# Second half of the expert FFN: spreading the gate weighting and the sort, taking the last two expert blocks out of the sort, and one PSUM accumulation for the whole value pass

A Trainium2 kernel in Tile, reviewed for correctness before it was run.

## The reference

~~~python
import jax, jax.numpy as jnp
from jax import lax
import numpy as np
D_MODEL = 2048
BATCH = 1
SEQ = 256
DEPTH = 1
CHUNK = 64
Q_BLOCK = 128
D_CONV = D_MODEL // 2
CONV_GROUPS = 8
CONV_K = 3
QK_NOPE = 128
QK_ROPE = 64
V_HEAD = 128
MLA_HEADS = (D_MODEL // 2) // V_HEAD
D_ATTN_OUT = MLA_HEADS * V_HEAD
Q_LORA = D_MODEL // 4
KV_LORA = D_MODEL // 4
ROPE_THETA = 10000.0
D_MIX = D_CONV + D_ATTN_OUT
IN_SPLIT_SIZES = (D_CONV, D_CONV, D_CONV, Q_LORA, KV_LORA, QK_ROPE)
IN_COLS = sum(IN_SPLIT_SIZES)
PEER_HEADS = 8
PEER_N_KEYS = 128
PEER_N_EXPERTS = PEER_N_KEYS * PEER_N_KEYS
PEER_QDIM = 256
PEER_TOPK = 16
PEER_TOKEN_BLOCK = 128
N_MOD = 6
EPS = 1e-6
NEG_INF = -1e30
kernel_name = 'hybrid_conv_mla_peer_adaln_block'
def rms_norm(x, g):
    x32 = x.astype(jnp.float32)
    y = x32 * lax.rsqrt(jnp.mean(x32 * x32, axis=-1, keepdims=True) + EPS)
    return (y * g.astype(jnp.float32)).astype(x.dtype)
def group_rms_norm(x, g, n_groups):
    shp = x.shape
    xg = x.reshape(shp[:-1] + (n_groups, shp[-1] // n_groups)).astype(jnp.float32)
    y = xg * lax.rsqrt(jnp.mean(xg * xg, axis=-1, keepdims=True) + EPS)
    return (y.reshape(shp) * g.astype(jnp.float32)).astype(x.dtype)
def rope_tables(seq, dim):
    inv = 1.0 / (ROPE_THETA ** (jnp.arange(0, dim, 2, dtype=jnp.float32) / dim))
    ang = jnp.arange(seq, dtype=jnp.float32)[:, None] * inv[None, :]
    return jnp.cos(ang), jnp.sin(ang)
def apply_rope(x, cos, sin):
    x32 = x.astype(jnp.float32)
    x1, x2 = jnp.split(x32, 2, axis=-1)
    out = jnp.concatenate([x1 * cos - x2 * sin, x2 * cos + x1 * sin], axis=-1)
    return out.astype(x.dtype)
def short_conv_mixer(b_gate, c_gate, h, conv_w):
    z = c_gate * h
    seq = z.shape[1]
    zp = jnp.pad(z, ((0, 0), (CONV_K - 1, 0), (0, 0)))
    y = conv_w[0] * zp[:, 0:seq]
    for k in range(1, CONV_K):
        y = y + conv_w[k] * zp[:, k:k + seq]
    return b_gate * y
def mla_attention(q_lat, kv_lat, k_rope_raw, g_q_lat, w_uq, g_kv_lat, w_ukv):
    bsz, seq, _ = q_lat.shape
    q = (rms_norm(q_lat, g_q_lat) @ w_uq).reshape(bsz, seq, MLA_HEADS, QK_NOPE + QK_ROPE)
    q_nope, q_rope = q[..., :QK_NOPE], q[..., QK_NOPE:]
    kv = (rms_norm(kv_lat, g_kv_lat) @ w_ukv).reshape(bsz, seq, MLA_HEADS, QK_NOPE + V_HEAD)
    k_nope, v = kv[..., :QK_NOPE], kv[..., QK_NOPE:]
    cos, sin = rope_tables(seq, QK_ROPE)
    q_rope = apply_rope(q_rope, cos[None, :, None, :], sin[None, :, None, :])
    k_rope = apply_rope(k_rope_raw, cos[None], sin[None])
    scale = (QK_NOPE + QK_ROPE) ** -0.5
    chunk_id = jnp.arange(seq) // CHUNK
    outs = []
    for blk in range(seq // Q_BLOCK):
        q0, q1 = blk * Q_BLOCK, (blk + 1) * Q_BLOCK
        s = (jnp.einsum('bqhd,bkhd->bhqk', q_nope[:, q0:q1], k_nope[:, :q1])
             + jnp.einsum('bqhr,bkr->bhqk', q_rope[:, q0:q1], k_rope[:, :q1])).astype(jnp.float32) * scale
        mask = chunk_id[None, :q1] <= chunk_id[q0:q1, None]
        s = jnp.where(mask, s, NEG_INF)
        p = jax.nn.softmax(s, axis=-1).astype(v.dtype)
        outs.append(jnp.einsum('bhqk,bkhd->bqhd', p, v[:, :q1]))
    o = jnp.concatenate(outs, axis=1)
    return o.reshape(bsz, seq, D_ATTN_OUT)
def peer_ffn(h, w_q, sub_keys, u_tab, v_tab):
    bsz, seq, d = h.shape
    q = (h @ w_q).reshape(bsz, seq, PEER_HEADS, 2, PEER_QDIM // 2)
    scores = jnp.einsum('bshpd,hpnd->bshpn', q, sub_keys).astype(jnp.float32)
    top_v, top_i = lax.top_k(scores, PEER_TOPK)
    cand = top_v[..., 0, :, None] + top_v[..., 1, None, :]
    cand = cand.reshape(bsz, seq, PEER_HEADS, PEER_TOPK * PEER_TOPK)
    best_v, best_i = lax.top_k(cand, PEER_TOPK)
    i1 = jnp.take_along_axis(top_i[..., 0, :], best_i // PEER_TOPK, axis=-1)
    i2 = jnp.take_along_axis(top_i[..., 1, :], best_i % PEER_TOPK, axis=-1)
    expert = i1 * PEER_N_KEYS + i2
    gate = jax.nn.softmax(best_v, axis=-1).astype(h.dtype)
    n_sel = PEER_HEADS * PEER_TOPK
    n_blk = (bsz * seq) // PEER_TOKEN_BLOCK
    hb = h.reshape(n_blk, PEER_TOKEN_BLOCK, d)
    eb = expert.reshape(n_blk, PEER_TOKEN_BLOCK, n_sel)
    gb = gate.reshape(n_blk, PEER_TOKEN_BLOCK, n_sel)
    def token_block(args):
        hx, ids, g = args
        u = u_tab[ids]
        a = jnp.einsum('td,tnd->tn', hx, u)
        act = jax.nn.gelu(a, approximate=False) * g
        return jnp.einsum('tn,tnd->td', act, v_tab[ids])
    out = lax.map(token_block, (hb, eb, gb))
    return out.reshape(bsz, seq, d)
def setup_inputs(seed: int = 0) -> dict:
    key = jax.random.key(seed)
    ks = jax.random.split(key, 20)
    f32 = jnp.float32
    nrm = lambda k, shape, s: jax.random.normal(k, shape, f32) * s
    gain = lambda k, shape: 1.0 + 0.02 * jax.random.normal(k, shape, f32)
    L = DEPTH
    return {
        'x': jax.random.normal(ks[0], (BATCH, SEQ, D_MODEL), f32),
        'c': jax.random.normal(ks[1], (BATCH, D_MODEL), f32),
        'w_ada': nrm(ks[2], (L, D_MODEL, N_MOD * D_MODEL), 0.5 * D_MODEL ** -0.5),
        'b_ada': nrm(ks[3], (L, N_MOD * D_MODEL), 0.02),
        'g_norm_mix': gain(ks[4], (L, D_MODEL)),
        'w_in': nrm(ks[5], (L, D_MODEL, IN_COLS), D_MODEL ** -0.5),
        'conv_w': nrm(ks[6], (L, CONV_K, D_CONV), CONV_K ** -0.5),
        'g_q_lat': gain(ks[7], (L, Q_LORA)),
        'w_uq': nrm(ks[8], (L, Q_LORA, MLA_HEADS * (QK_NOPE + QK_ROPE)), Q_LORA ** -0.5),
        'g_kv_lat': gain(ks[9], (L, KV_LORA)),
        'w_ukv': nrm(ks[10], (L, KV_LORA, MLA_HEADS * (QK_NOPE + V_HEAD)), KV_LORA ** -0.5),
        'g_out_conv': gain(ks[11], (L, D_CONV)),
        'g_out_attn': gain(ks[12], (L, D_ATTN_OUT)),
        'w_out': nrm(ks[13], (L, D_MIX, D_MODEL), D_MIX ** -0.5),
        'g_norm_ffn': gain(ks[14], (L, D_MODEL)),
        'peer_w_q': nrm(ks[15], (L, D_MODEL, PEER_HEADS * PEER_QDIM), D_MODEL ** -0.5),
        'peer_sub_keys': nrm(ks[16], (L, PEER_HEADS, 2, PEER_N_KEYS, PEER_QDIM // 2), (PEER_QDIM // 2) ** -0.5),
        'peer_u': nrm(ks[17], (L, PEER_N_EXPERTS, D_MODEL), D_MODEL ** -0.5),
        'peer_v': nrm(ks[18], (L, PEER_N_EXPERTS, D_MODEL), PEER_HEADS ** -0.5),
        'g_final': gain(ks[19], (D_MODEL,)),
    }
def reference(x, c, w_ada, b_ada, g_norm_mix, w_in, conv_w, g_q_lat, w_uq, g_kv_lat, w_ukv,
              g_out_conv, g_out_attn, w_out, g_norm_ffn, peer_w_q, peer_sub_keys, peer_u, peer_v, g_final):
    split_at = np.cumsum(IN_SPLIT_SIZES)[:-1].tolist()
    c_act = jax.nn.silu(c)
    for l in range(DEPTH):
        mod = c_act @ w_ada[l] + b_ada[l]
        sh_m, sc_m, gt_m, sh_f, sc_f, gt_f = [m[:, None, :] for m in jnp.split(mod, N_MOD, axis=-1)]
        h = rms_norm(x, g_norm_mix[l]) * (1 + sc_m) + sh_m
        proj = h @ w_in[l]
        b_g, c_g, h_c, q_lat, kv_lat, k_rope_raw = jnp.split(proj, split_at, axis=-1)
        conv_out = short_conv_mixer(b_g, c_g, h_c, conv_w[l])
        attn_out = mla_attention(q_lat, kv_lat, k_rope_raw, g_q_lat[l], w_uq[l],
                                 g_kv_lat[l], w_ukv[l])
        merged = jnp.concatenate([group_rms_norm(conv_out, g_out_conv[l], CONV_GROUPS),
                                  group_rms_norm(attn_out, g_out_attn[l], MLA_HEADS)], axis=-1)
        x = x + gt_m * (merged @ w_out[l])
        h2 = rms_norm(x, g_norm_ffn[l]) * (1 + sc_f) + sh_f
        x = x + gt_f * peer_ffn(h2, peer_w_q[l], peer_sub_keys[l], peer_u[l], peer_v[l])
    return rms_norm(x, g_final)
_drawn_inputs = setup_inputs
def setup_inputs(seed=0):
    import zlib
    import numpy as np
    out = dict(_drawn_inputs(seed))
    spreads = {}
    factors = {'g_norm_mix': 6.227,
     'g_q_lat': 8.0,
     'g_kv_lat': 8.0,
     'g_out_conv': 53.746,
     'g_out_attn': 21.419,
     'g_norm_ffn': 24.758,
     'g_final': 24.733}
    for name, (base, spread) in spreads.items():
        noise = np.random.default_rng([zlib.crc32(name.encode()), seed]).standard_normal(out[name].shape)
        drawn = base * np.exp(spread * noise) if base else spread * noise
        out[name] = __import__('jax').numpy.asarray(drawn.astype(out[name].dtype))
    for name, factor in factors.items():
        out[name] = (out[name] * factor).astype(out[name].dtype)
    return out
~~~

## The kernel before

This version passed the check below.

Parts that the change does not touch are left out, as marked.

~~~python
from contextlib import ExitStack
import numpy as np
import concourse.bass as bass
import concourse.tile as tile
from concourse import mybir
from concourse._compat import with_exitstack
F32 = mybir.dt.float32
F32R = mybir.dt.float32r
BF = mybir.dt.bfloat16
U32 = mybir.dt.uint32
I32 = mybir.dt.int32
AF = mybir.ActivationFunctionType
ALU = mybir.AluOpType
AX = mybir.AxisListType
PSUM = bass.MemoryType.PSUM
DRAM = bass.MemoryType.DRAM
D = 2048
T = 256
NC_ = D // 128
EPS = 1e-6
NEG = -1e30
HEADS = 8
PHEADS = 8
TOPK = 16
NBLK = 128
UPART = 64
WRAW = 3
ARBUFS = 0
S2BUFS = 7
SIDE = 3.3
HPP = 60
HPU = 100
HPV = 0
T0_TO = 81
T1_FROM = 28
T1_TO = 111
SORT_SIDE = 3.0
ADA_STEPS = (3, 3, 2)
ADA_LAST = (0, 1, 1)
PACE = (48 - sum(ADA_LAST)) / 43.0
ADA_PE = (2, 3, 6, 7, 10, 13)
ABLK = 8
TB = 16
VEC = {}
_off = 0
for _n, _w in (("c", 16), ("b_ada", 80), ("g_norm_mix", 16), ("g_norm_ffn", 16), ("conv_w", 24),
               ("g_q_lat", 4), ("g_kv_lat", 4), ("g_out_conv", 8), ("g_out_attn", 8)):
    VEC[_n] = _off
    _off += _w
NVEC = _off
class Halves:
    def __init__(self, parts):
        self.parts = parts
    def __getitem__(self, key):
        return self.parts[key[1] // 8][:, key[1] % 8]
def AGENDA(attend, conv_norm):
    return {
        3: [lambda: attend(0, 0)],
        5: [lambda: attend(1, 0)],
        7: [lambda: attend(1, 2)],
        9: [lambda: attend(0, 4)],
        11: [lambda: attend(1, 4)],
        13: [lambda: attend(1, 6)],
        15: [lambda: conv_norm(0, 4, "cn0")],
        17: [lambda: conv_norm(4, 2, "cn1")],
    }
@with_exitstack
def hybrid_block_kernel(
    ctx: ExitStack,
    tc: tile.TileContext,
    xT: bass.AP,
    vecs: bass.AP,
    w_ada: bass.AP,
    w_ada01: bass.AP,
    w_in: bass.AP,
    w_in0: bass.AP,
    w_uq: bass.AP,
    w_ukv: bass.AP,
    w_out: bass.AP,
    w_q: bass.AP,
    keys: bass.AP,
    peer_u: bass.AP,
    peer_v: bass.AP,
    b_gtf: bass.AP,
    g_final: bass.AP,
    c_rope: bass.AP,
    c_mask: bass.AP,
    c_mats: bass.AP,
    out: bass.AP,
):
    nc = tc.nc
    V, S, PE = nc.vector, nc.scalar, nc.tensor
    cst = ctx.enter_context(tc.tile_pool(name="cst", bufs=1))
    wp = ctx.enter_context(tc.tile_pool(name="wp", bufs=2))
    psp = ctx.enter_context(tc.tile_pool(name="psp", bufs=8, space=PSUM))
    drp = ctx.enter_context(tc.tile_pool(name="drp", bufs=1, space=DRAM))
    gd = drp.tile([T // TB, 128, 128, TB], F32, name="gd")
    xd = drp.tile([2, 128, 2048], F32, name="xd")
    actd = drp.tile([NBLK * 128, T], F32, name="actd")
    def ps_tile(name):
        return psp.tile([128, 512], F32, tag="ps", name=name)
    ident = cst.tile([128, 128], F32, name="ident")
    ones = cst.tile([128, 128], F32, name="ones")
    V.memset(ones, 1.0)
    iota = cst.tile([128, 128], F32, name="iota")
    nc.gpsimd.iota(iota, pattern=[[1, 128]], base=0, channel_multiplier=0,
                   allow_small_or_imprecise_dtypes=True)
    pidx = cst.tile([128, 1], F32, name="pidx")
    nc.gpsimd.iota(pidx, pattern=[[0, 1]], base=0, channel_multiplier=1,
                   allow_small_or_imprecise_dtypes=True)
    modc = cst.tile([128, 5, 16], F32, name="modc")
    cact = cst.tile([128, 16], F32, name="cact")
    def load_raw(src, name):
        raw = wp.tile([128, 2048], F32, tag="wraw", name=name, bufs=WRAW)
        nc.sync.dma_start(raw, src)
        return raw
    def load_split(src, name, hp=HPP, alloc=None):
        raw = load_raw(src, "r" + name)
        with tc.high_priority(offset=hp):
            if alloc is not None:
                hi, lo = alloc("h" + name), alloc("l" + name)
            else:
                hi = wp.tile([128, 2048], F32R, tag="whi", name="h" + name)
                lo = wp.tile([128, 2048], F32R, tag="wlo", name="l" + name)
            S.activation(hi, raw, AF.Copy)
            V.tensor_tensor(lo, raw, hi.bitcast(F32), ALU.subtract)
        return hi, lo
    def split_to(src, hi, lo):
        S.activation(hi, src, AF.Copy)
        V.tensor_tensor(lo, src, hi.bitcast(F32), ALU.subtract)
    def mm3(dst, w, rhs, ncx, woff=0, sets=None):
        whi, wlo = w
        rhi, rlo = rhs
        sets = sets or (tuple(range(ncx)),)
        for cs in sets:
            for c in cs:
                sl = slice((woff + c) * 128, (woff + c + 1) * 128)
                PE.matmul(dst, lhsT=whi[:, sl], rhs=rhi[:, c], start=(c == sets[0][0]), stop=False)
                PE.matmul(dst, lhsT=whi[:, sl], rhs=rlo[:, c], start=False, stop=False)
            for c in cs:
                sl = slice((woff + c) * 128, (woff + c + 1) * 128)
                PE.matmul(dst, lhsT=wlo[:, sl], rhs=rhi[:, c], start=False, stop=(c == sets[-1][-1]))
    def rstd_of(pool, tag, ss, n, shape, name, bufs):
        def mk(k):
            return pool.tile(shape, F32, tag=tag, name=f"{name}{k}", bufs=bufs)
# ... lines 146 to 152 left out
        V.scalar_tensor_tensor(r, v, 1.5, r, ALU.add, ALU.mult)
        return r
    def ada_acc(acc, m, k, pool=None):
        if pool is None:
            raw = load_raw(w_ada[m - 2, k], f"ada{m}_{k}")
        else:
            raw = pool.tile([128, 2048], F32, tag="ar", name=f"ada{m}_{k}", bufs=ARBUFS)
            nc.sync.dma_start(raw, w_ada[m - 2, k])
        if k == 0:
            V.tensor_scalar(acc, raw, cact[:, 0:1], None, ALU.mult)
        else:
            V.scalar_tensor_tensor(acc, raw, cact[:, k:k + 1], acc, ALU.mult, ALU.add)
    with tc.tile_pool(name="pre", bufs=1) as pre:
        def s2(name):
            return pre.tile([128, 512], F32, tag="s2", name=name, bufs=S2BUFS)
        def t8(name, dt=F32, shape=(128, 8, 256)):
            return pre.tile(list(shape), dt, tag="t8", name=name, bufs=6)
        vec = pre.tile([128, NVEC], F32, name="vec")
        nc.sync.dma_start(vec, vecs)
        nc.sync.dma_start(ident, c_mats[:, 0])
        perm = pre.tile([128, 128], F32, name="perm")
        zsel = pre.tile([128, 31], F32, name="zsel")
        V.memset(zsel, 0.0)
        V.memset(zsel[:, 15:16], 1.0)
        def vcol(name, i):
            o = VEC[name] + i
            return vec[:, o:o + 1]
        xt = pre.tile([128, 16, 256], F32, name="xt")
        for i in range(2):
            nc.sync.dma_start(xt[:, 8 * i:8 * i + 8], xT[:, 8 * i:8 * i + 8])
        rope_t = pre.tile([128, 2, 256], F32, name="rope_t")
        mask_t = pre.tile([128, 2, 512], F32, name="mask_t")
# ... lines 185 to 190 left out
        def spawn(gen):
            pending.append(gen)
            step(gen)
        def step(gen):
            if next(gen, StopIteration) is StopIteration:
                pending.remove(gen)
        def tick():
            for gen in list(pending):
                step(gen)
        def drain():
            while pending:
                tick()
        def ada_finish(m, acc):
            p = ps_tile(f"adaps{m}")
            for j in range(16):
                PE.matmul(p[:16, :128], lhsT=zsel[:, 15 - j:31 - j], rhs=acc[:, j * 128:(j + 1) * 128],
# ... lines 207 to 212 left out
        def ada_cols(m, c0, src):
# ... lines 214 to 217 left out
            if m in (1, 4):
                g = VEC["g_norm_mix" if m == 1 else "g_norm_ffn"] + c0
                V.scalar_tensor_tensor(dst, dst, 1.0, vec[:, g:g + n], ALU.add, ALU.mult)
        def ada_stream(ms):
            for m in ms:
                acc = t8(f"acc{m}", shape=(128, 2048))
                for k in range(16):
                    ada_acc(acc, m, k, pre if ARBUFS else None)
                    if k == 15:
                        spawn(ada_finish(m, acc))
                    yield
        def small(name, n):
            return pre.tile([128, n], F32, tag="sm", name=name, bufs=6)
# ... lines 231 to 234 left out
        def rstd_cols(ps, k, n, nm):
# ... lines 236 to 242 left out
            V.scalar_tensor_tensor(r, v, 1.5, r, ALU.add, ALU.mult)
            return r
        def rstd_bc(r, cols, nm):
            pb = ps_tile(nm)
            for i, c in enumerate(cols):
                PE.matmul(pb[:, i * 128:(i + 1) * 128], lhsT=r[:, c:c + 1].to_broadcast([128, 128]),
                          rhs=ident, start=True, stop=True)
            return pb
        def big(tag, name, dt=F32R, shape=(128, 16, 256)):
            return cst.tile(list(shape), dt, tag=tag, name=name)
        def shift_split(src, shift, hi, lo):
            S.activation(hi, src, AF.Identity, bias=shift)
            V.scalar_tensor_tensor(lo, src, shift, hi.bitcast(F32), ALU.add, ALU.subtract)
        sacc = s2("sacc")
        for c in range(16):
            sq = s2(f"xsq{c}")
            S.activation(sq[:, :256], xt[:, c], AF.Square)
            if c == 0:
                V.tensor_copy(sacc[:, :256], sq[:, :256])
            else:
                V.tensor_tensor(sacc[:, :256], sacc[:, :256], sq[:, :256], ALU.add)
        pss = ps_tile("xss")
        ss_cols(pss, sacc, 0)
        rb0 = rstd_bc(rstd_cols(pss, 2, D, "n0"), (0, 1), "n0b")
        r0 = pre.tile([128, 256], F32, name="r0")
# ... lines 268 to 270 left out
        def feed(x):
            tick()
            pace[0] += x
            while pace[0] >= 1.0:
                pace[0] -= 1.0
                next(ada, None)
        h = big("T1", "hhi"), big("T2", "hlo")
        NG0 = w_in0.shape[0]
        pin = [ps_tile(f"pin{i}") for i in range(2 * NG0)]
        xsv = {}
        def ada_q(q):
            for m in (1, 0):
                acc = s2(f"acc{m}_{q}")
                prow = ps_tile(f"adarow{m}_{q}")
                for kg in range(4):
                    raw = t8(f"ada{m}_{q}_{kg}", shape=(128, 4, 512))
# ... lines 287 to 320 left out
        krT = pre.tile([128, 256], F32, name="krT")
        kr2 = pre.tile([128, 2, 256], F32, name="kr2")
        V.memset(kr2, 0.0)
        qrT = pre.tile([128, 4, 256], F32, name="qrT")
        ym = big("T3a", "ym", F32, (128, 8, 256))
        def lat_chain(which, gname):
# ... lines 327 to 346 left out
            split_to(lat[:, sl], lathi[:, sl], latlo[:, sl])
        def rope(dst, raw, nm, after=None):
            yield
            sw = ps_tile(nm + "sw")
# ... lines 351 to 447 left out
        ATT_SCALE = float(192 ** -0.5)
        def attend(qt, h0):
            nk = qt + 1
            kv = 128 * nk
            G = 4 // nk
# ... lines 453 to 463 left out
            st = pre.tile([128, 3, 4], F32, tag="st", name=nm + "st", bufs=3)
# ... lines 465 to 525 left out
        for q in range(4):
# ... lines 527 to 555 left out
            if q == 0:
                nc.sync.dma_start(perm, c_mats[:, 1])
                nc.sync.dma_start(rope_t, c_rope)
                nc.sync.dma_start(mask_t, c_mask)
        conv_group(0, [pin_nt(9 + i) for i in range(3)])
        conv_group(1)
# ... lines 562 to 564 left out
        vt = pre.tile([128, 2, 1024], F32, tag="t8", name="vt", bufs=6)
# ... lines 566 to 580 left out
        def wout_evict(dt, p):
# ... lines 582 to 584 left out
            if dt == 0:
                V.tensor_copy(sacc1[:, :256], sq[:, :256])
            else:
                V.tensor_tensor(sacc1[:, :256], sacc1[:, :256], sq[:, :256], ALU.add)
        def wout_scale(dt):
            S.activation(xs1[:, dt], xt[:, dt], AF.Copy, scale=modc[:, 4, dt:dt + 1])
        ws = [load_split(w_out[dt], f"wout{dt}") for dt in range(2)]
        pw = [ps_tile(f"pwout{dt}") for dt in range(2)]
        for k in range(2):
            for c in sets[k]:
                sl = slice(c * 128, (c + 1) * 128)
                for dt in range(2):
                    for i in range(2):
                        PE.matmul(pw[dt][:, :256], lhsT=ws[dt][0][:, sl], rhs=mgs[c // 8][i][:, c % 8],
                                  start=(k == 0 and c == sets[0][0] and i == 0), stop=False)
            if k == 0:
                tick()
            for dt in range(2):
                for c in sets[k]:
                    PE.matmul(pw[dt][:, :256], lhsT=ws[dt][1][:, c * 128:(c + 1) * 128], rhs=mgs[c // 8][0][:, c % 8],
                              start=False, stop=(k == 1 and c == sets[1][-1]))
            if k == 0:
                drain()
# ... lines 608 to 617 left out
        for _ in ada:
            pass
        drain()
        h2 = big("T1", "h2hi"), Halves([big(t, "h2lo" + t, F32R, (128, 8, 256)) for t in ("T3a", "T3b")])
        pss1 = ps_tile("x1ss")
        ss_cols(pss1, sacc1, 0)
        rb1 = rstd_bc(rstd_cols(pss1, 2, D, "n1"), (0, 1), "n1b")
# ... lines 625 to 629 left out
        for tt in range(2):
            x1 = t8(f"x1_{tt}", shape=(128, 2048))
            for d4 in range(4):
                p = ps_tile(f"x1p{tt}_{d4}")
                for j in range(4):
                    PE.transpose(p[:, j * 128:(j + 1) * 128],
                                 xt[:, 4 * d4 + j, tt * 128:(tt + 1) * 128], ident)
                S.activation(x1[:, d4 * 512:(d4 + 1) * 512], p, AF.Copy)
            S.dma_start(xd[tt], x1)
    ap_ = ctx.enter_context(tc.tile_pool(name="ap", bufs=1))
    gp = ctx.enter_context(tc.tile_pool(name="gp", bufs=2))
    sp = ctx.enter_context(tc.tile_pool(name="sp", bufs=1))
    def a8(name, shape=(128, 8, 256), dt=F32):
        return ap_.tile(list(shape), dt, tag="A", name=name, bufs=UPART // ABLK)
    def g8(name, shape, dt=F32):
        return gp.tile(list(shape), dt, tag="G", name=name)
    keyT = a8("keyT", (128, 16, 128))
    S.dma_start(keyT, keys)
    qT = [a8(f"qT{i}") for i in range(2)]
    sc = [a8(f"sc{i}", (128, 16, 128)) for i in range(2)]
    tks = a8("tks", (128, 2048))
    svs = [tks[:, i * 256:(i + 1) * 256].rearrange("p (h k) -> p h k", k=16) for i in range(2)]
    sis = [tks[:, 512 + i * 256:768 + i * 256].bitcast(U32).rearrange("p (h k) -> p h k", k=16)
           for i in range(2)]
    sifs = [tks[:, 1024 + i * 256:1280 + i * 256].rearrange("p (h k) -> p h k", k=16) for i in range(2)]
    def m1(name, dt=F32):
        return sp.tile([128, 256], dt, tag="m1", name=name, bufs=5)
    def e2(name):
        return sp.tile([128, 512], F32, tag="e2", name=name, bufs=4)
# ... lines 659 to 664 left out
    def key_scores(q4):
        for tt in range(2):
            ps = ps_tile(f"psc{q4}_{tt}")
            for j in range(4):
                hp = 4 * q4 + j
# ... lines 670 to 673 left out
    def key_topk(q4):
        for tt in range(2):
            for hp in range(4 * q4, 4 * q4 + 4):
                top16(svs[tt][:, hp], sis[tt][:, hp], sc[tt][:, hp], e2(f"tmp{tt}_{hp}")[:, :128])
    for nt in range(16):
        w = load_split(w_q[nt], f"wq{nt}")
        p = ps_tile(f"pq{nt}")
        mm3(p[:, :256], w, h2, 16)
        S.activation(qT[nt // 8][:, nt % 8], p[:, :256], AF.Copy)
        if nt % 4 == 0 and nt:
            key_scores(nt // 4 - 1)
        if nt % 4 == 1 and nt > 1:
            key_topk(nt // 4 - 1)
    i1T, i2T, gT = [m1(n) for n in ("i1T", "i2T", "gT")]
    work = cst.tile([128, 4096], F32, tag="T2", name="work")
    gmax = [work[:, 2048 + 128 * i:2176 + 128 * i] for i in range(2)]
    stages = {}
    def oh_make(tt, q):
        ohs = []
        for j in range(2):
            oh = e2(f"oh{tt}_{q}_{j}").rearrange("p (j a i) -> p j a i", j=2, a=2)
            for jj in range(2):
                t = tt * 128 + q * 4 + 2 * j + jj
                V.tensor_scalar(oh[:, jj, 0], iota, i2T[:, t:t + 1], None, ALU.is_equal)
                V.tensor_scalar(oh[:, jj, 1], iota, i1T[:, t:t + 1], gT[:, t:t + 1],
                                ALU.is_equal, ALU.mult)
            ohs.append(oh)
        return ohs
    def oh_use(tt, q, ohs):
        tb, qq = divmod(q, TB // 4)
        if qq == 0:
            stages[tt, tb] = g8(f"stage{tt}_{tb}", (128, 128, TB))
        stage = stages[tt, tb]
        p = ps_tile(f"gps{tt}_{q}")
        for j in range(4):
            oh = ohs[j // 2]
# ... lines 710 to 713 left out
        if qq == TB // 4 - 1:
            S.dma_start(gd[tt * (128 // TB) + tb], stage)
            if tb == 0:
                V.tensor_reduce(gmax[tt], stage, AX.X, ALU.max)
            else:
                mx = e2(f"mx{tt}_{tb}")[:, :128]
                V.tensor_reduce(mx, stage, AX.X, ALU.max)
                V.tensor_tensor(gmax[tt], gmax[tt], mx, ALU.max)
    def side_steps():
        key_scores(3)
        yield 0.5
        key_topk(3)
        yield 8.0
        held = None
        for tt in range(2):
            V.tensor_copy(sifs[tt], sis[tt])
            tk = sp.tile([128, 2048], F32, tag="tk", name=f"tk{tt}")
            cand = g8(f"cand{tt}", (128, 8, 16, 16))
            svv = svs[tt].rearrange("p (h two) k -> p h two k", two=2)
            sfv = sifs[tt].rearrange("p (h two) k -> p h two k", two=2)
            V.tensor_tensor(cand, svv[:, :, 0].unsqueeze(3).to_broadcast([128, 8, 16, 16]),
                            svv[:, :, 1].unsqueeze(2).to_broadcast([128, 8, 16, 16]), ALU.add)
            yield 2.7
            bv = tk[:, 768:896].rearrange("p (h k) -> p h k", k=16)
            bi = tk[:, 896:1024].bitcast(U32).rearrange("p (h k) -> p h k", k=16)
            for hh in range(8):
                top16(bv[:, hh], bi[:, hh], cand[:, hh].rearrange("p a b -> p (a b)"),
                      e2(f"tmc{tt}_{hh}")[:, :256])
                yield 1.7
            bs = tk[:, 1024:1152].bitcast(U32).rearrange("p (h k) -> p h k", k=16)
            sel = tk[:, 1152:1536].rearrange("p (s h k) -> p s h k", s=3, k=16)
            for which in range(2):
                if which == 0:
                    V.tensor_single_scalar(bs, bi, 4, ALU.logical_shift_right)
                else:
                    V.tensor_single_scalar(bs, bi, 15, ALU.bitwise_and)
                bf = tk[:, 1536:1664].rearrange("p (h k) -> p h k", k=16)
                V.tensor_copy(bf, bs)
                eq = g8(f"eq{tt}_{which}", (128, 8, 16, 16))
                V.tensor_tensor(eq, bf.unsqueeze(3).to_broadcast([128, 8, 16, 16]),
                                iota[:, :16].unsqueeze(1).unsqueeze(1).to_broadcast([128, 8, 16, 16]),
# ... lines 755 to 759 left out
                yield 4.4
            gs = tk[:, 1664:1680].rearrange("p (a h) -> p a h", a=2)
            V.tensor_tensor(sel[:, 2], bv, bv[:, :, 0:1].to_broadcast([128, 8, 16]), ALU.subtract)
            S.activation(sel[:, 2], sel[:, 2], AF.Exp)
# ... lines 764 to 766 left out
            yield 3.0
            pt = ps_tile(f"selT{tt}")
            for i in range(3):
                PE.transpose(pt[:, i * 128:(i + 1) * 128], sel[:, i].rearrange("p h k -> p (h k)"), ident)
            ts_ = slice(tt * 128, (tt + 1) * 128)
            V.tensor_copy(i1T[:, ts_], pt[:, 0:128])
            V.tensor_copy(i2T[:, ts_], pt[:, 128:256])
            V.tensor_copy(gT[:, ts_], pt[:, 256:384])
            yield 1.0
            for q in range(32):
                ohs = oh_make(tt, q)
                if held is not None:
                    oh_use(*held)
                held = (tt, q, ohs)
                yield 1.8
        oh_use(*held)
        yield 0.1
    def gtf_steps(acc):
        for k in range(16):
            ada_acc(acc, 5, k)
            yield
    def gtf_finish(acc):
        bt = g8("bt", (128, 2048))
        nc.gpsimd.dma_start(bt, b_gtf.partition_broadcast(128))
        for j in range(4):
            p = ps_tile(f"gtfp{j}")
            sl = slice(j * 512, (j + 1) * 512)
            PE.matmul(p, lhsT=ones, rhs=acc[:, sl], start=True, stop=True)
            V.tensor_tensor(acc[:, sl], p, bt[:, sl], ALU.add)
    perm = cst.tile([128, 128], U32, name="perm_idx")
    miss = cst.tile([128, 1], I32, name="miss")
    def sort_steps():
        tri = work[:, 0:128]
        V.tensor_scalar(tri, iota, pidx, None, ALU.is_gt)
        cls = work[:, 128:640].rearrange("p (c i) -> p c i", c=4)
        for tt in range(2):
            V.tensor_single_scalar(gmax[tt], gmax[tt], 0.0, ALU.is_gt)
        V.tensor_tensor(cls[:, 1], gmax[0], gmax[1], ALU.mult)
        V.tensor_tensor(cls[:, 0], gmax[0], cls[:, 1], ALU.subtract)
        V.tensor_tensor(cls[:, 2], gmax[1], cls[:, 1], ALU.subtract)
        V.tensor_tensor(cls[:, 3], gmax[0], cls[:, 2], ALU.add)
        V.tensor_scalar(cls[:, 3], cls[:, 3], -1.0, 1.0, ALU.mult, ALU.add)
        yield 1.5
        pt = ps_tile("clstot")
        for c in range(4):
            PE.matmul(pt[:, c:c + 1], lhsT=cls[:, c], rhs=ones[:, 0:1], start=True, stop=True)
        tot = work[:, 1408:1416]
        V.tensor_copy(tot[:, 0:4], pt[:, 0:4])
        PE.matmul(pt[:, 8:12], lhsT=ones, rhs=tot[:, 0:4], start=True, stop=True)
        V.tensor_copy(tot[:, 4:8], pt[:, 8:12])
        yield 1.5
        pr = ps_tile("rank")
        PE.matmul(pr, lhsT=tri, rhs=cls.rearrange("p c i -> p (c i)"), start=True, stop=False,
                  skip_group_check=True)
        for c in range(4):
            for k in range(c + 1):
                PE.matmul(pr[:, c * 128:(c + 1) * 128], lhsT=tot[:, k:k + 1].to_broadcast([128, 128]),
                          rhs=tri if k == c else ones, start=False, stop=(c == 3 and k == 3),
                          skip_group_check=True)
        rk = e2("rk")
        V.tensor_tensor(rk, cls.rearrange("p c i -> p (c i)"), pr, ALU.mult)
        rank = work[:, 640:1024].rearrange("p (c i) -> p c i", c=3)
        V.tensor_reduce(rank[:, 0], rk.rearrange("p (c i) -> p i c", c=4), AX.X, ALU.add)
        ri = rank[:, 1].bitcast(U32)
        rj = rank[:, 2].bitcast(U32)
        V.tensor_copy(ri, rank[:, 0])
        V.tensor_single_scalar(rj, ri, 7, ALU.logical_shift_right)
        V.tensor_single_scalar(ri, ri, 127, ALU.bitwise_and)
        plo = work[:, 1024:1280].rearrange("p (c i) -> p c i", c=2)
        V.tensor_copy(plo[:, 0], ri)
        V.tensor_copy(plo[:, 1], rj)
        lim = work[:, 1416:1420]
        V.tensor_scalar(lim[:, 0:1], tot[:, 4:5], -1.0, 128.0 * T1_FROM, ALU.mult, ALU.add)
        V.tensor_tensor(lim[:, 1:2], tot[:, 4:5], tot[:, 5:6], ALU.add)
        V.tensor_tensor(lim[:, 2:3], lim[:, 1:2], tot[:, 6:7], ALU.add)
        V.tensor_single_scalar(lim[:, 1:2], lim[:, 1:2], -128.0 * T0_TO, ALU.add)
        V.tensor_single_scalar(lim[:, 2:3], lim[:, 2:3], -128.0 * T1_TO, ALU.add)
        V.tensor_reduce(lim[:, 3:4], lim[:, 0:3], AX.X, ALU.max)
        V.tensor_single_scalar(lim[:, 3:4], lim[:, 3:4], 0.0, ALU.is_gt)
        V.tensor_copy(miss, lim[:, 3:4])
        yield 4.0
        pi = ps_tile("inv")
        for ch in range(8):
            isl = slice(ch * 16, (ch + 1) * 16)
            oh = a8(f"sl{ch}", (128, 2, 16, 128), BF)
            vals = a8(f"sv{ch}", (128, 16, 2, 128), BF)
            it = iota.unsqueeze(1).to_broadcast([128, 16, 128])
            for i in range(2):
                V.tensor_tensor(oh[:, i], it, plo[:, i, isl].unsqueeze(2).to_broadcast([128, 16, 128]),
                                ALU.is_equal)
                yield 2.4
            V.tensor_scalar(vals[:, :, 0], oh[:, 1], pidx, None, ALU.mult)
            V.tensor_tensor(vals[:, :, 1], oh[:, 1], iota[:, isl].unsqueeze(2).to_broadcast([128, 16, 128]),
                            ALU.mult)
            yield 3.2
            for i in range(16):
                PE.matmul(pi[:, :256], lhsT=oh[:, 0, i], rhs=vals[:, i].rearrange("p a b -> p (a b)"),
                          start=(ch == 0 and i == 0), stop=(ch == 7 and i == 15))
        pf = work[:, 1280:1408]
        V.tensor_copy(pf, pi[:, 0:128])
        V.scalar_tensor_tensor(pf, pi[:, 128:256], 128.0, pf, ALU.mult, ALU.add)
        V.tensor_copy(perm, pf)
        yield 1.0
    side = side_steps()
    budget = 0.0
    def pay(x):
        nonlocal budget
        budget += x
        while budget > 0:
            st = next(side, None)
            if st is None:
                break
            budget -= st
    ab = []
    def weigh(k):
        gg = g8(f"gg{k}", (128, T // TB, ABLK, TB))
        nc.gpsimd.dma_start(gg, gd[:, :, k * ABLK:(k + 1) * ABLK, :].rearrange("tb p i t -> p tb i t"))
        av = ab[k].rearrange("p i (a t) -> p i a t", t=TB)
        V.tensor_tensor(av, av, gg.rearrange("p a i t -> p i a t"), ALU.mult)
        nc.gpsimd.dma_start(actd[k * ABLK * 128:(k + 1) * ABLK * 128].rearrange("(i p) t -> p i t", p=128), ab[k])
    for i1 in range(NBLK):
        if i1 % ABLK == 0:
            ab.append(a8(f"A{i1}"))
        w = load_split(peer_u[i1], f"u{i1}", HPU)
        p = ps_tile(f"pu{i1}")
        mm3(p[:, :256], w, h2, 16)
        S.activation(ab[-1][:, i1 % ABLK], p[:, :256], AF.Gelu)
        if i1 < UPART:
            pay(SIDE)
        else:
            if i1 == UPART:
                for _ in side:
                    pass
                gtf = sp.tile([128, 2048], F32, tag="tk", name="gtf")
                gts = gtf_steps(gtf)
                side = sort_steps()
                budget = 0.0
                for k in range(UPART // ABLK):
                    weigh(k)
            if i1 % ABLK == ABLK - 1:
                weigh(i1 // ABLK)
            pay(SORT_SIDE)
            if i1 % 3 == 2:
                next(gts, None)
            if i1 == NBLK - 10:
                for _ in gts:
                    pass
                gtf_finish(gtf)
    for _ in side:
        pass
    v_rows = peer_v.rearrange("b p d -> (b p) d")
    def gather(b, tag=""):
        ix = bass.IndirectOffsetOnAxis(ap=perm[:, b:b + 1], axis=0)
        raw = wp.tile([128, 2048], F32, tag="wraw", name=f"rv{tag}{b}", bufs=WRAW)
        nc.gpsimd.indirect_dma_start(raw, None, v_rows, ix)
        av = m1(f"m{tag}{b}")
        nc.gpsimd.indirect_dma_start(av, None, actd[:, :], ix)
        return raw, av
    def split_v(b, raw, av, tts, tag=""):
        with tc.high_priority(offset=HPV):
            hi = wp.tile([128, 2048], F32R, tag="whi", name=f"hv{tag}{b}")
            lo = wp.tile([128, 2048], F32R, tag="wlo", name=f"lv{tag}{b}")
            S.activation(hi, raw, AF.Copy)
            V.tensor_tensor(lo, raw, hi.bitcast(F32), ALU.subtract)
        mh = m1(f"mh{tag}{b}", F32R)
        ml = m1(f"ml{tag}{b}", F32R)
        cs = slice(tts[0] * 128, (tts[-1] + 1) * 128)
        split_to(av[:, cs], mh[:, cs], ml[:, cs])
        return hi, lo, mh, ml
    def vmm(po, ops, tt, first, last):
        whi, wlo, mh, ml = ops
        tsl = slice(tt * 128, (tt + 1) * 128)
        for i, (lhs, rhs) in enumerate(((mh, whi), (mh, wlo), (ml, whi))):
            for d4 in range(4):
                PE.matmul(po[tt * 4 + d4], lhsT=lhs[:, tsl], rhs=rhs[:, d4 * 512:(d4 + 1) * 512],
                          start=(first and i == 0), stop=(last and i == 2))
    def passes(units, tag):
        po = [ps_tile(f"po{tag}{i}") for i in range(8)]
        seen = {tt: [b for b, tts in units if tt in tts] for tt in range(2)}
        for b, tts in units:
            raw, av = gather(b, tag)
            ops = split_v(b, raw, av, tts, tag)
            for tt in tts:
                vmm(po, ops, tt, b == seen[tt][0], b == seen[tt][-1])
            yield b, po
    oacc = cst.tile([128, 2, 2048], F32, tag="T2", name="oacc")
    for tt in range(2):
        nc.sync.dma_start(oacc[:, tt], xd[tt])
    rest = []
    main = []
    for b in range(NBLK):
        tts = [b < T0_TO, T1_FROM <= b < T1_TO]
        main.append((b, [tt for tt in range(2) if tts[tt]]))
        rest.append((b, [tt for tt in range(2) if not tts[tt]]))
    main = [u for u in main if u[1]]
    rest = [u for u in rest if u[1]]
    def add_up(po, j, tt, name):
        ds_ = slice(j * 512, (j + 1) * 512)
        tmp = e2(name)
        V.tensor_tensor(tmp, po[tt * 4 + j], gtf[:, ds_], ALU.mult)
        V.tensor_tensor(oacc[:, tt, ds_], oacc[:, tt, ds_], tmp, ALU.add)
    flag = nc.values_load(miss[0:1, 0:1], min_val=0, max_val=1)
    with tc.If(flag > 0):
        for _, po in passes(rest, "x"):
            pass
        for tt in range(2):
            for j in range(4):
                add_up(po, j, tt, f"evx{tt}_{j}")
    gfin = a8("gfin", (128, 2048))
    nc.sync.dma_start(gfin, g_final.partition_broadcast(128))
    for _, po in passes(main, ""):
        pass
    for tt in range(2):
        fs = sp.tile([128, 4], F32, tag="fs", name=f"fs{tt}", bufs=2)
        for d4 in range(4):
            add_up(po, d4, tt, f"ev{tt}_{d4}")
            sq = e2(f"fsq{tt}_{d4}")
            S.activation(sq, oacc[:, tt, d4 * 512:(d4 + 1) * 512], AF.Square, accum_out=fs[:, d4:d4 + 1])
        fsum = sp.tile([128, 1], F32, tag="fsum", name=f"fsum{tt}", bufs=2)
        V.tensor_reduce(fsum, fs, AX.X, ALU.add)
        r = rstd_of(sp, "frs", fsum, D, [128, 1], f"fr{tt}", 4)
        for d4 in range(4):
            ds_ = slice(d4 * 512, (d4 + 1) * 512)
            V.tensor_tensor(oacc[:, tt, ds_], oacc[:, tt, ds_], gfin[:, ds_], ALU.mult)
        for hf in range(2):
            hs = slice(hf * 1024, (hf + 1) * 1024)
            if hf:
                S.activation(oacc[:, tt, hs], oacc[:, tt, hs], AF.Copy, scale=r)
            else:
                V.tensor_scalar(oacc[:, tt, hs], oacc[:, tt, hs], r, None, ALU.mult)
            (S if hf else nc.sync).dma_start(out[tt * 128:(tt + 1) * 128, hs], oacc[:, tt, hs])
def _col(a):
    a = np.asarray(a).reshape(-1, 128)
    return np.ascontiguousarray(a.T)
def _lhs_tiles(w):
    k, n = w.shape
    return np.ascontiguousarray(w.reshape(k // 128, 128, n // 128, 128).transpose(2, 1, 0, 3)).reshape(
        n // 128, 128, k)
def _consts():
    f = np.float32
    inv = (f(1.0) / (f(10000.0) ** (np.arange(0, 64, 2, dtype=f) / f(64)))).astype(f)
    ang = (np.arange(T, dtype=f)[:, None] * inv[None, :]).astype(f)
    cos, sin = np.cos(ang).T, np.sin(ang).T
    rope = np.empty((128, 2, T), f)
    rope[:, 0] = np.tile(cos, (4, 1))
# ... lines 1012 to 1014 left out
    m0 = np.where((np.arange(128)[None] // 64) <= (q[:, None] // 64), f(0), f(NEG))
    m1 = np.where((np.arange(256)[None] // 64) <= ((q[:, None] + 128) // 64), f(0), f(NEG))
    mask[:, 0] = np.tile(m0, (1, 4))
    mask[:, 1] = np.tile(m1, (1, 2))
# ... lines 1019 to 1023 left out
    mats[:, 1] = pm
    return rope, mask, mats
def kernel(**inputs):
    import concourse.bacc as _bacc
# ... lines 1028 to 1057 left out
    pu = a["peer_u"][0].reshape(128, 128, 16, 128).transpose(0, 3, 2, 1).reshape(128, 128, 2048)
    pv = a["peer_v"][0].reshape(128, 128, 2048)
    rope, mask, mats = _consts()
    named = [("xT", xT), ("vecs", vecs), ("w_ada", w_ada), ("w_ada01", ada01), ("w_in", w_in), ("w_in0", w_in0), ("w_uq", uq), ("w_ukv", ukv),
             ("w_out", w_out), ("w_q", w_q), ("keys", keys), ("peer_u", pu), ("peer_v", pv),
             ("b_gtf", a["b_ada"][0][5 * D:]), ("g_final", a["g_final"]),
             ("c_rope", rope), ("c_mask", mask), ("c_mats", mats)]
    nc = _bacc.Bacc("TRN2", target_bir_lowering=False, num_devices=1)
    arrays, args = {}, []
    for name, arr in named:
        arr = np.ascontiguousarray(arr)
        arrays[f"in_{name}_dram"] = arr
        args.append(nc.dram_tensor(f"in_{name}_dram", arr.shape, _mybir.dt.from_np(arr.dtype),
                                   kind="ExternalInput").ap())
    args.append(nc.dram_tensor("out_0_dram", (T, D), _mybir.dt.from_np(np.dtype("float32")),
                               kind="ExternalOutput").ap())
    with _tile.TileContext(nc) as tc:
        hybrid_block_kernel(tc, *args)
    r = _run(nc, [arrays], core_ids=[0])
    return r.results[0]["out_0_dram"].reshape(1, T, D)
~~~

## The change

The change shortens the gap between the expert-up loop and the value pass. The last two expert blocks are left out of the sort: their ranking flags are cleared, their rows in `actd` are zeroed, and their activations stay in SBUF to be multiplied with directly loaded `peer_v` blocks. Those products open the eight accumulators while the sort is still finishing. Gathered rows now use the eight-slot `A` pool, the sort starts later, and the rare fallback for uncovered blocks adds into the same accumulators in the middle of the stream.

~~~diff
--- before.py
+++ after.py
@@ -30,12 +30,16 @@
 SIDE = 3.3
 HPP = 60
 HPU = 100
 HPV = 0
-T0_TO = 81
+T0_TO = 80
 T1_FROM = 28
-T1_TO = 111
-SORT_SIDE = 3.0
+T1_TO = 109
+SORT_FROM = 82
+SORT_SIDE = 2.2
+TAIL = 2
+AHEAD = 4
+REST_AT = 15
 ADA_STEPS = (3, 3, 2)
 ADA_LAST = (0, 1, 1)
 PACE = (48 - sum(ADA_LAST)) / 43.0
 ADA_PE = (2, 3, 6, 7, 10, 13)
@@ -800,22 +804,23 @@
         V.tensor_scalar(tri, iota, pidx, None, ALU.is_gt)
         cls = work[:, 128:640].rearrange("p (c i) -> p c i", c=4)
         for tt in range(2):
             V.tensor_single_scalar(gmax[tt], gmax[tt], 0.0, ALU.is_gt)
+            V.memset(gmax[tt][:, NBLK - TAIL:], 0.0)
         V.tensor_tensor(cls[:, 1], gmax[0], gmax[1], ALU.mult)
         V.tensor_tensor(cls[:, 0], gmax[0], cls[:, 1], ALU.subtract)
         V.tensor_tensor(cls[:, 2], gmax[1], cls[:, 1], ALU.subtract)
         V.tensor_tensor(cls[:, 3], gmax[0], cls[:, 2], ALU.add)
         V.tensor_scalar(cls[:, 3], cls[:, 3], -1.0, 1.0, ALU.mult, ALU.add)
-        yield 1.5
+        yield 3.0
         pt = ps_tile("clstot")
         for c in range(4):
             PE.matmul(pt[:, c:c + 1], lhsT=cls[:, c], rhs=ones[:, 0:1], start=True, stop=True)
         tot = work[:, 1408:1416]
         V.tensor_copy(tot[:, 0:4], pt[:, 0:4])
         PE.matmul(pt[:, 8:12], lhsT=ones, rhs=tot[:, 0:4], start=True, stop=True)
         V.tensor_copy(tot[:, 4:8], pt[:, 8:12])
-        yield 1.5
+        yield 3.0
         pr = ps_tile("rank")
         PE.matmul(pr, lhsT=tri, rhs=cls.rearrange("p c i -> p (c i)"), start=True, stop=False,
                   skip_group_check=True)
         for c in range(4):
@@ -843,9 +848,9 @@
         V.tensor_single_scalar(lim[:, 2:3], lim[:, 2:3], -128.0 * T1_TO, ALU.add)
         V.tensor_reduce(lim[:, 3:4], lim[:, 0:3], AX.X, ALU.max)
         V.tensor_single_scalar(lim[:, 3:4], lim[:, 3:4], 0.0, ALU.is_gt)
         V.tensor_copy(miss, lim[:, 3:4])
-        yield 4.0
+        yield 5.0
         pi = ps_tile("inv")
         for ch in range(8):
             isl = slice(ch * 16, (ch + 1) * 16)
             oh = a8(f"sl{ch}", (128, 2, 16, 128), BF)
@@ -857,9 +862,9 @@
                 yield 2.4
             V.tensor_scalar(vals[:, :, 0], oh[:, 1], pidx, None, ALU.mult)
             V.tensor_tensor(vals[:, :, 1], oh[:, 1], iota[:, isl].unsqueeze(2).to_broadcast([128, 16, 128]),
                             ALU.mult)
-            yield 3.2
+            yield 4.4
             for i in range(16):
                 PE.matmul(pi[:, :256], lhsT=oh[:, 0, i], rhs=vals[:, i].rearrange("p a b -> p (a b)"),
                           start=(ch == 0 and i == 0), stop=(ch == 7 and i == 15))
         pf = work[:, 1280:1408]
@@ -877,14 +882,23 @@
             if st is None:
                 break
             budget -= st
     ab = []
-    def weigh(k):
+    held = list(range(UPART // ABLK))
+    def weigh(k, n=ABLK):
         gg = g8(f"gg{k}", (128, T // TB, ABLK, TB))
         nc.gpsimd.dma_start(gg, gd[:, :, k * ABLK:(k + 1) * ABLK, :].rearrange("tb p i t -> p tb i t"))
         av = ab[k].rearrange("p i (a t) -> p i a t", t=TB)
-        V.tensor_tensor(av, av, gg.rearrange("p a i t -> p i a t"), ALU.mult)
-        nc.gpsimd.dma_start(actd[k * ABLK * 128:(k + 1) * ABLK * 128].rearrange("(i p) t -> p i t", p=128), ab[k])
+        gv = gg.rearrange("p a i t -> p i a t")
+        V.tensor_tensor(av[:, :n], av[:, :n], gv[:, :n], ALU.mult)
+        put(k, n)
+        return av, gv
+    def put(k, n):
+        S.dma_start(actd[k * ABLK * 128:(k * ABLK + n) * 128].rearrange("(i p) t -> p i t", p=128), ab[k][:, :n])
+    zero = e2("zero")
+    V.memset(zero, 0.0)
+    S.dma_start(actd[(NBLK - TAIL) * 128:].rearrange("(i p) t -> p i t", p=128),
+                zero.rearrange("p (i t) -> p i t", i=TAIL))
     for i1 in range(NBLK):
         if i1 % ABLK == 0:
             ab.append(a8(f"A{i1}"))
         w = load_split(peer_u[i1], f"u{i1}", HPU)
@@ -892,91 +906,119 @@
         mm3(p[:, :256], w, h2, 16)
         S.activation(ab[-1][:, i1 % ABLK], p[:, :256], AF.Gelu)
         if i1 < UPART:
             pay(SIDE)
-        else:
-            if i1 == UPART:
-                for _ in side:
-                    pass
-                gtf = sp.tile([128, 2048], F32, tag="tk", name="gtf")
-                gts = gtf_steps(gtf)
-                side = sort_steps()
-                budget = 0.0
-                for k in range(UPART // ABLK):
-                    weigh(k)
-            if i1 % ABLK == ABLK - 1:
-                weigh(i1 // ABLK)
+            continue
+        if i1 == UPART:
+            for _ in side:
+                pass
+            gtf = sp.tile([128, 2048], F32, tag="tk", name="gtf")
+            gts = gtf_steps(gtf)
+            side = sort_steps()
+            budget = 0.0
+        if i1 % 2 == 0 and held:
+            weigh(held.pop(0))
+        if i1 % ABLK == ABLK - 1 and i1 < NBLK - 1:
+            weigh(i1 // ABLK)
+        if i1 == NBLK - TAIL - 1:
+            last = weigh(i1 // ABLK, ABLK - TAIL)
+        if i1 >= NBLK - TAIL:
+            r = i1 % ABLK
+            V.tensor_tensor(last[0][:, r], last[0][:, r], last[1][:, r], ALU.mult)
+        if i1 >= SORT_FROM:
             pay(SORT_SIDE)
-            if i1 % 3 == 2:
-                next(gts, None)
-            if i1 == NBLK - 10:
-                for _ in gts:
-                    pass
-                gtf_finish(gtf)
+        if i1 % 3 == 2:
+            next(gts, None)
+        if i1 == NBLK - 10:
+            for _ in gts:
+                pass
+            gtf_finish(gtf)
     for _ in side:
         pass
     v_rows = peer_v.rearrange("b p d -> (b p) d")
-    def gather(b, tag=""):
-        ix = bass.IndirectOffsetOnAxis(ap=perm[:, b:b + 1], axis=0)
-        raw = wp.tile([128, 2048], F32, tag="wraw", name=f"rv{tag}{b}", bufs=WRAW)
-        nc.gpsimd.indirect_dma_start(raw, None, v_rows, ix)
-        av = m1(f"m{tag}{b}")
-        nc.gpsimd.indirect_dma_start(av, None, actd[:, :], ix)
-        return raw, av
-    def split_v(b, raw, av, tts, tag=""):
+    po = [ps_tile(f"po{i}") for i in range(8)]
+    def index(b):
+        return bass.IndirectOffsetOnAxis(ap=perm[:, b:b + 1], axis=0)
+    def v_raw(b, name):
+        raw = a8(f"rv{name}", (128, 2048))
+        if b >= 0:
+            nc.gpsimd.indirect_dma_start(raw, None, v_rows, index(b))
+        else:
+            nc.sync.dma_start(raw, peer_v[NBLK + b])
+        return raw
+    def v_block(raw, av, mm, tts, name, start=(), stop=()):
         with tc.high_priority(offset=HPV):
-            hi = wp.tile([128, 2048], F32R, tag="whi", name=f"hv{tag}{b}")
-            lo = wp.tile([128, 2048], F32R, tag="wlo", name=f"lv{tag}{b}")
+            hi = wp.tile([128, 2048], F32R, tag="whi", name=f"hv{name}")
+            lo = wp.tile([128, 2048], F32R, tag="wlo", name=f"lv{name}")
             S.activation(hi, raw, AF.Copy)
             V.tensor_tensor(lo, raw, hi.bitcast(F32), ALU.subtract)
-        mh = m1(f"mh{tag}{b}", F32R)
-        ml = m1(f"ml{tag}{b}", F32R)
+        mh, ml = mm
         cs = slice(tts[0] * 128, (tts[-1] + 1) * 128)
         split_to(av[:, cs], mh[:, cs], ml[:, cs])
-        return hi, lo, mh, ml
-    def vmm(po, ops, tt, first, last):
-        whi, wlo, mh, ml = ops
-        tsl = slice(tt * 128, (tt + 1) * 128)
-        for i, (lhs, rhs) in enumerate(((mh, whi), (mh, wlo), (ml, whi))):
-            for d4 in range(4):
-                PE.matmul(po[tt * 4 + d4], lhsT=lhs[:, tsl], rhs=rhs[:, d4 * 512:(d4 + 1) * 512],
-                          start=(first and i == 0), stop=(last and i == 2))
-    def passes(units, tag):
-        po = [ps_tile(f"po{tag}{i}") for i in range(8)]
-        seen = {tt: [b for b, tts in units if tt in tts] for tt in range(2)}
-        for b, tts in units:
-            raw, av = gather(b, tag)
-            ops = split_v(b, raw, av, tts, tag)
+        for tt in tts:
+            tsl = slice(tt * 128, (tt + 1) * 128)
+            for i, (lhs, rhs) in enumerate(((mh, hi), (mh, lo), (ml, hi))):
+                for d4 in range(4):
+                    PE.matmul(po[tt * 4 + d4], lhsT=lhs[:, tsl], rhs=rhs[:, d4 * 512:(d4 + 1) * 512],
+                              start=(tt in start and i == 0), stop=(tt in stop and i == 2))
+    def stream(units, tag, raws=()):
+        raws = list(raws)
+        final = {}
+        for n, (b, tts) in enumerate(units):
             for tt in tts:
-                vmm(po, ops, tt, b == seen[tt][0], b == seen[tt][-1])
-            yield b, po
+                final[tt] = n
+        for n, (b, tts) in enumerate(units):
+            if n % 8 == 0:
+                mc = g8(f"m{tag}{n}", (128, 8, 256))
+            if n % 4 == 0:
+                mm = wp.tile([128, 4, 2, 256], F32R, tag="wraw", name=f"mm{tag}{n}", bufs=WRAW)
+            if n >= len(raws):
+                raws.append(v_raw(b, f"{tag}{b}"))
+            nc.gpsimd.indirect_dma_start(mc[:, n % 8], None, actd[:, :], index(b))
+            v_block(raws[n], mc[:, n % 8], (mm[:, n % 4, 0], mm[:, n % 4, 1]), tts, f"{tag}{b}",
+                    stop=[tt for tt in tts if tag == "" and final[tt] == n])
+            yield n
+    units = []
+    rest = []
+    for b in range(NBLK):
+        tts = [b < T0_TO, T1_FROM <= b < T1_TO]
+        units.append((b, [tt for tt in range(2) if tts[tt]]))
+        rest.append((b, [tt for tt in range(2) if not tts[tt]]))
+    both = [u for u in units if len(u[1]) == 2]
+    ones_ = [u for u in units if len(u[1]) == 1]
+    rest = [u for u in rest if u[1]]
+    main = []
+    late = ones_[-4:]
+    ones_ = ones_[:-4]
+    while both or ones_:
+        if both:
+            main.append(both.pop(0))
+        if ones_:
+            main.append(ones_.pop(0))
+    main += late
     oacc = cst.tile([128, 2, 2048], F32, tag="T2", name="oacc")
     for tt in range(2):
         nc.sync.dma_start(oacc[:, tt], xd[tt])
-    rest = []
-    main = []
-    for b in range(NBLK):
-        tts = [b < T0_TO, T1_FROM <= b < T1_TO]
-        main.append((b, [tt for tt in range(2) if tts[tt]]))
-        rest.append((b, [tt for tt in range(2) if not tts[tt]]))
-    main = [u for u in main if u[1]]
-    rest = [u for u in rest if u[1]]
+    tails = [v_raw(i - TAIL, f"d{i}") for i in range(TAIL)]
+    raws = [v_raw(b, f"{b}") for b, _ in main[:AHEAD]]
+    for i in range(TAIL):
+        v_block(tails[i], ab[-1][:, ABLK - TAIL + i], [m1(f"m{x}d{i}", F32R) for x in "hl"], (0, 1), f"d{i}",
+                start=(0, 1) if i == 0 else ())
+    gfin = None
+    for n in stream(main, "", raws):
+        if n == REST_AT:
+            flag = nc.values_load(miss[0:1, 0:1], min_val=0, max_val=1)
+            with tc.If(flag > 0):
+                for _ in stream(rest, "x"):
+                    pass
+        if n == len(main) - 20:
+            gfin = a8("gfin", (128, 2048))
+            nc.sync.dma_start(gfin, g_final.partition_broadcast(128))
     def add_up(po, j, tt, name):
         ds_ = slice(j * 512, (j + 1) * 512)
         tmp = e2(name)
         V.tensor_tensor(tmp, po[tt * 4 + j], gtf[:, ds_], ALU.mult)
         V.tensor_tensor(oacc[:, tt, ds_], oacc[:, tt, ds_], tmp, ALU.add)
-    flag = nc.values_load(miss[0:1, 0:1], min_val=0, max_val=1)
-    with tc.If(flag > 0):
-        for _, po in passes(rest, "x"):
-            pass
-        for tt in range(2):
-            for j in range(4):
-                add_up(po, j, tt, f"evx{tt}_{j}")
-    gfin = a8("gfin", (128, 2048))
-    nc.sync.dma_start(gfin, g_final.partition_broadcast(128))
-    for _, po in passes(main, ""):
-        pass
     for tt in range(2):
         fs = sp.tile([128, 4], F32, tag="fs", name=f"fs{tt}", bufs=2)
         for d4 in range(4):
             add_up(po, d4, tt, f"ev{tt}_{d4}")
~~~

## The check

The check is the build for the chip, then a run in the instruction-level simulator with its race detector on. The run must end, and the outputs must be finite and agree with the reference within bounds. The ways it can end:

A. it passes
B. a data race: two accesses to the same memory (SBUF, PSUM or DRAM) that nothing orders, a PSUM bank conflict among them
C. a semaphore race: a wait that different increments can meet, or an increment or clear that is not ordered with a wait and can change what the wait sees
D. deadlock or hang: instructions wait on each other for ever, whether the build finds the cycle, the simulator stops, or the run times out
E. NaN or inf turns up in an output or on the way
F. wrong values: finite, but they differ from the reference by more than the check allows
G. a read of memory that was never written or still holds another tile's data, or an access out of bounds
H. the build refuses the kernel: no space, an operand or instruction that the hardware rules do not allow, or a check of the builder such as low-precision accumulation
I. the chip stops the program with an error

## The review, before the run

**Tail experts, the main new logic.** `V.memset(gmax[tt][:, NBLK - TAIL:], 0.0)` follows the `is_gt`, and `gmax` is indexed [i2, i1]. Columns 126 and 127 therefore drop out of classes 0 to 2 and land in class 3.
- Their `actd` rows 126*128 onward come from `zero`: 512 floats viewed as 2 x 256, matching 256 rows. `weigh(15, 6)` writes only blocks 120 to 125, so the writes are disjoint and every row is written. A gathered tail row contributes zero.
- The direct path reads `ab[-1][:, 6 + i]` and `peer_v[126 + i]`, with the same expert on the same partition.
- Rows 6 and 7 are multiplied by `last[1][:, r]` after their own Gelu. `gg15` covers all eight rows and lives until that read; the pool has two `G` slots.

**PSUM.** `po` takes all eight banks, one tile per bank, and no later `ps_tile` exists. `pi` is read before the sort ends, so the eighth bank becomes free.
- Start is set once per bank: tail 0, `i == 0`, for both `tt`.
- `main` has 52 two-tile units plus 57 single units, 109 in all. The last unit for tt 0 is n = 102 and for tt 1 is n = 108, and `final` gives exactly those. The fallback sets neither start nor stop.
- Every matmul writes the full 512 columns of its bank, so no other group clears its written-bits.

**Coverage.** Main handles tt 0 for b < 80 and tt 1 for 28 <= b < 109; `rest` is the exact complement. `lim` uses the same constants, so a wrong guess costs time, not correctness. A uniform estimate over 126 blocks gives about 79.7, 108.9 and 29.3 blocks against limits of 80, 109 and 28. The branch may well be taken, so it must be right.

**The If in mid-stream.** At n = 15 the current `mc` (n = 8..15) and `mm` (n = 12..15) are fully used. Every raw tile created so far is consumed too, because prefetch stops at four. No rotating tile straddles the branch. `po` does, as `oacc` did before. The generator yields outside `tc.high_priority`.

**`A` slots (8).** A64's first write precedes `weigh(0)` in code and needs a slot that `weigh(0)` frees. The store that frees it is now `S.dma_start`, on the engine that also runs the blocked Gelu. Strict code order on ScalarE would be a cycle. Other ready work may pass a first write that waits for its slot, and the store depends on nothing from A64, so it goes first.
- Blocks 0 to 7 are weighed by i1 = 78, before the sort starts at 82.
- At the end: A120, two tails and four raws make seven. `gfin` takes one slot late and leaves seven rotating.

**Other slots.** `mm` is 2048 four-byte words, like every `wraw` tile. `mc` matches `G`. The tail uses four of five `m1` slots after `i1T`, `i2T` and `gT` are dead. `zero` fits `e2`. No pool grows.

**Ordering.** `actd` is a tracked DRAM tile: stores now go through ScalarE's queue, and the gathers read `actd[:, :]` afterwards. `gd` is complete because `side` is drained at i1 = 64 before the first `weigh`. The put of rows 0 to 5 overlaps writes to rows 6 and 7 only, which are disjoint bytes. `oacc` waits for `work` through tag `T2`.

**Partial tiles.** Single units fill half of an `mm` slice, and only that half (`tsl`) is read. The last `mc` fills five slices and reads five.

**Sort budget.** Steps sum to 85.6 against 46 x 2.2 = 101; the remainder is drained anyway.

**Numerics.** The same hi/lo split and three products are used; only the summation order changes.

**Least trusted:** the A64 wait with its freeing store on ScalarE, then the accumulation group left open across `tc.If`.

A 81%, B 3%, C 1%, D 5%, E 1%, F 3%, G 2%, H 3%, I 1%

Forecast: A

## The result

The version passed the check. It also gave the right result on a Trainium2 chip.

## An earlier try

An earlier version of this change deadlocked:

~~~text
DeadlockException: Deadlock detected!
Tile mmx0_15034 (needed by I-15032, BassTileConditionalBlock from kernel.py::1010) is waiting for a slot of tag 'wraw' of pool 'wp' (bufs=3); only 1 of that tag's slots is held (by mm12_14918), but this control-flow block can't start until as many are free as its body uses.
If the tiles on a line above must be live at the same time, raise bufs= for their tag or give some of them another tag.
  line 1116, in kernel: with _tile.TileContext(nc) as tc:
~~~

From that version to this one:

~~~diff
--- before.py
+++ after.py
@@ -32,19 +32,19 @@
 HPU = 100
 HPV = 0
 T0_TO = 80
 T1_FROM = 28
 T1_TO = 109
 SORT_FROM = 82
 SORT_SIDE = 2.2
 TAIL = 2
 AHEAD = 4
-REST_AT = 14
+REST_AT = 15
 ADA_STEPS = (3, 3, 2)
 ADA_LAST = (0, 1, 1)
 PACE = (48 - sum(ADA_LAST)) / 43.0
 ADA_PE = (2, 3, 6, 7, 10, 13)
 ABLK = 8
 TB = 16
 VEC = {}
 _off = 0
 for _n, _w in (("c", 16), ("b_ada", 80), ("g_norm_mix", 16), ("g_norm_ffn", 16), ("conv_w", 24),
~~~

## Why

**The branch in mid-stream.** The earlier try decides this place. It differs by one line, `REST_AT = 14` against `REST_AT = 15`, and the build refused it.

In code order, that try first wrote `mm12` in trip n = 12. The conditional came after trip 14. Trip 15, the last user of `mm12[:, 3]`, came after the conditional.

The body streams 76 `rest` units, four to an `mm` tile. That makes 19 tiles rotating through the three `wraw` slots, so the body needs all three. The message says one was held, "by mm12_14918", and that the block "can't start until as many are free as its body uses".

The conditional therefore waited for `mm12`, and `mm12` waited for trip 15. Trip 15 could not move ahead. Its unit is block 7 for tt 0, which adds into `po[0]` to `po[3]`, and the body's blocks from 80 up add into the same banks.

With 15, the rotating tiles are all finished at the branch:
- `mm12` covers n = 12 to 15, and `mc8` covers n = 8 to 15.
- Each `raws[n]` so far has been split. Prefetch is `main[:AHEAD]`, four units.
- `gfin` is not written until n = 89.

The whole body can then be placed. A branch after n = 11 would leave `mc8` holding one of the two `G` slots, while the body's ten `mc` tiles use both. By the same rule it should be refused (not run).

**One accumulation across tails, stream and branch.** `start=(0, 1) if i == 0 else ()` sets start on the first product of the first tail only, once in each of the eight banks. `po` is not rotated inside the branch, so holding all eight banks there costs no slot. `stop` is given only for `tag == ""`, at n = 102 for tt 0 and n = 108 for tt 1.

The Trainium skill's page on PSUM says a first-matmul flag clears the written-bits of its whole bank in the quadrants written. A start left on a later unit would have replaced the sum so far with no error on the chip (not run).

**Tail experts.** The memset of `gmax[tt][:, NBLK - TAIL:]` puts them in the last class. Ranks within a class run column by column, so the two last columns fill blocks 126 and 127, which `main` never reaches and the fallback gathers. The `zero` store makes those `actd` rows finite and keeps them from counting twice. `put(k, n)` with n = 6 leaves them alone. Without the store, such a gather would read DRAM that was never written; a full `put` of eight weighted rows would let the fallback add the tail again (neither was run).

**Slots of tag `A`.** At i1 = 64, `A64` is first written before `weigh(0)` in the code, and the eight slots are held by `A0` to `A56`. The store in `put` frees `A0` and needs nothing from `A64`, so it may go first. Slot cycles are found at build time, and this version built.

**Row order of the gathers.** `actd` is a Tile DRAM tile. The stores through ScalarE's queue and the gathers of `actd[:, :]` are ordered by Tile's tracking, and the race detector reported nothing.

**Not settled.** Nothing printed says whether `flag > 0` held in the simulator or on the chip. The build placed the branch body either way, but its arithmetic may not have been exercised. The gain in time is not shown either.

## On a chip

The version also gave the right result on a Trainium2 chip, so the main path is not left open there, but whether that run entered the `tc.If` is not shown. The Trainium skill's PSUM page says written-bits persist from earlier kernels; the code's start flag on each of the eight banks is what makes this pass independent of that state.

## The review in hindsight

The forecast was right. The step that decided it is the paragraph on the branch: "At n = 15 the current `mc` (n = 8..15) and `mm` (n = 12..15) are fully used", and "No rotating tile straddles the branch." The earlier try failed because `mm12` did straddle it, one trip sooner; `mc8` straddled it too, though the message does not name it.

The list of least trusted points left out this tight one. The review put its least trust in "the A64 wait with its freeing store on ScalarE" and in the open accumulation group, and settled the branch position, correctly, in a few sentences. It never said what a straddling tile would cost: the body needs all three `wraw` slots, both `G` slots and all eight `A` slots free at once. Counting the 76 `rest` units against those slots would have shown that `REST_AT` must fall on the last trip of a group of eight, and before `gfin` takes an `A` slot, with no margin of a trip on either side.

The other counts hold: 109 units, final trips 102 and 108, and 85.6 against 101 for the sort. The point about coverage is also sound, that a wrong limit costs time and not correctness, provided the fallback itself is right.

## What to carry to other kernels

When a Tile conditional is moved into the middle of a loop with rotating tiles, list every tag its body uses and count the slots still held at that trip. The block cannot start until as many are free, or already held by tiles that the body itself uses (like `po` here), as the body uses, and a tile with a user that must run after the block does not give its slot up before it. Tiles filled over several trips, of a tag whose slots the body needs in full, tie the legal position to the end of their group, so a constant such as `REST_AT` must be checked against each group length, and again whenever a group length or prefetch depth changes.
